# A change to a kernel

A Trainium2 kernel in raw Bass. Each change is traced through the code before it is run; then its result is given, and at the end why.

## The inputs

From the reference program:

~~~python
D_MODEL = 1024
BATCH = 1
SEQ = 512
DEPTH = 2
CHUNK = 64
RMS_EPS = 1e-6
S5_WIDTH = 512
S5_GROUP_CH = 16
S5_GROUPS = S5_WIDTH // S5_GROUP_CH
S5_STATE = 64
ML_HEADS = 4
ML_HEAD_DIM = 128
ML_WIDTH = ML_HEADS * ML_HEAD_DIM
ML_CONV = 4
AB_IN = S5_WIDTH + 3 * ML_WIDTH
AB_OUT = S5_WIDTH + ML_WIDTH
SWA_Q_HEADS = 16
SWA_KV_HEADS = 2
SWA_GROUP = SWA_Q_HEADS // SWA_KV_HEADS
SWA_HEAD_DIM = 64
SWA_WINDOW = 128
SWA_WIN_CHUNKS = SWA_WINDOW // CHUNK
SWA_QKV = (SWA_Q_HEADS + 2 * SWA_KV_HEADS) * SWA_HEAD_DIM
N_REL_BUCKETS = 32
REL_MAX_DIST = 128
D_FF = 2816
FFN_CONV = 3
N_EVEN = (DEPTH + 1) // 2
N_ODD = DEPTH // 2
kernel_name = 'hybrid_s5_mlstm_swa_convffn'
~~~

The reference program's inputs, by name, type and shape:

~~~text
x: float32 [1, 512, 1024]
rel_bias: float32 [32, 16]
norm_mix_g: float32 [2, 1024]
norm_ffn_g: float32 [2, 1024]
norm_final_g: float32 [1024]
ffn_w_up: float32 [2, 1024, 5632]
ffn_conv_w: float32 [2, 3, 2816]
ffn_conv_b: float32 [2, 2816]
ffn_w_down: float32 [2, 2816, 1024]
ab_w_in: float32 [1, 1024, 2048]
s5_log_dt: float32 [1, 32]
s5_a_re: float32 [1, 32, 64]
s5_a_im: float32 [1, 32, 64]
s5_b_re: float32 [1, 32, 64, 16]
s5_b_im: float32 [1, 32, 64, 16]
s5_c_re: float32 [1, 32, 16, 64]
s5_c_im: float32 [1, 32, 16, 64]
s5_d: float32 [1, 512]
s5_w_glu: float32 [1, 512, 512]
ml_conv_w: float32 [1, 4, 512]
ml_conv_b: float32 [1, 512]
ml_w_q: float32 [1, 4, 128, 128]
ml_w_k: float32 [1, 4, 128, 128]
ml_w_gates: float32 [1, 1536, 8]
ml_b_gates: float32 [1, 8]
ml_norm_g: float32 [1, 512]
ab_w_out: float32 [1, 1024, 1024]
swa_w_qkv: float32 [1, 1024, 1280]
swa_b_qkv: float32 [1, 1280]
swa_sinks: float32 [1, 16]
swa_w_o: float32 [1, 1024, 1024]
~~~

## The kernel

This version passes the check below. Parts that the changes do not touch are left out, as marked.

~~~python
from contextlib import ExitStack
import numpy as np
import concourse.bass as bass
from concourse import mybir
P = 128
SEQ = 512
DM = 1024
KB = DM // P
D_FF = 2816
FJ = D_FF // P
HEADS = 4
SB = SEQ // P
# ... lines 13 to 17 left out
QH, AHD, WIN = 16, 64, 64
NC = SEQ // WIN
KW = 2 * WIN + 1
# ... lines 21 to 31 left out
T_DN = [T_UP[0] + 2 * FJ, T_UP[1] + 2 * FJ]
T_QKV = T_DN[0] + 3 * KB
NQKV = 10
T_WO = T_QKV + NQKV
T_END = T_DN[1] + 3 * KB
assert T_WO + KB == T_UP[1] and T_END % 2 == 1
O_IN, O_QK, O_GLU, O_OUT = 0, 16, 24, 28
O_UP = [36, 106]
O_DN = [O_UP[0] + 2 * FJ, O_UP[1] + 2 * FJ]
O_QKV = O_DN[0] + KB
O_WO = O_QKV + NQKV
assert O_WO + KB == O_UP[1]
RAWS, RING = 2, 4
# ... lines 45 to 48 left out
for _n, _w in (("g_mix0", KB), ("g_ffn0", KB), ("g_mix1", KB), ("g_ffn1", KB), ("g_fin", KB),
               ("fw0", 4 * FJ), ("fw1", 4 * FJ), ("mlw", 4 * HEADS), ("mlb", HEADS), ("mlg", HEADS),
               ("bqkv", NQKV), ("sink", QH // 2), ("bgate", 1), ("ddiag", GROUPS),
               ("ldt", PAIRS), ("are", PAIRS), ("aim", PAIRS), ("wg", 12 * 8)):
    _col(_n, _w)
NCOL = sum(w for _, w in COLS.values())
OUT_TILES = [T_YA, T_YA, T_YA + 1, T_YA + 1] + [T_OUT + k for k in range(4)]
# ... lines 56 to 61 stand in the diff
    return t + 1 if t < T_QK else t if t < T_GLU else t - 2
class Steps:
    def __init__(self, sem):
        self.sem, self.n, self.i, self.per = sem, 0, None, 0
    def up(self, ins):
        ins.then_inc(self.sem, 1)
        self.n += 1
    def value(self):
        return self.n if self.i is None else self.i * self.per + self.n
    def enter(self, i, per):
        self.i, self.per, self.base = i, per, self.n
    def leave(self, iters):
        assert self.n - self.base == self.per, (self.n - self.base, self.per)
        self.i, self.n = None, self.base + self.per * iters
def build(nc, wstream, xT, params, bc, consts, band, outT, u_scratch, y_scratch):
# ... lines 77 to 79 left out
    def sem(name):
        return ctx.enter_context(nc.semaphore(name))
# ... lines 82 to 91 left out
    whi = sb("whi", [P, RING, 8 * P], f32r)
    wlo = sb("wlo", [P, RING, 8 * P], f32r)
    xn_at = top[0]
    xhi = sb("xhi", [P, KB, SEQ], f32r)
    xlo = sb("xlo", [P, KB, SEQ], f32r)
# ... lines 97 to 106 left out
    def col(name, j=0, parts=P):
        o = COLS[name][0] + j
        return prm[0:parts, o:o + 1]
    def cols(name, parts=P):
        o, n = COLS[name]
        return prm[0:parts, o:o + n]
    base = top[0]
    end = nc.sbuf_usable_end
    def plan(*items, start=base):
        o, out = start, []
        for name, shape, dt in items:
            out.append(at(name, shape, o, dt))
            o += size(shape)
        assert o <= end, (items[0][0], o - end)
        return out
    h_at = end - size([P, KB, SEQ]) - (end - size([P, KB, SEQ])) % 64
    h = at("h", [P, KB, SEQ], h_at)
    ahi, alo, gpad, cbuf, sbuf, vbuf, abuf = plan(
        ("ahi", [P, FJ, SEQ], f32r), ("alo", [P, FJ, SEQ], f32r), ("gpad", [P, 2 + SEQ], f32),
        ("cbuf", [P, SEQ], f32), ("sbuf", [P, SEQ], f32), ("vbuf", [P, SEQ], f32), ("abuf", [P, SEQ], f32))
    assert base + 2 * size([P, FJ, SEQ]) + 5 * 2112 <= h_at
    F2 = [P, PAIRS, P]
    (fre, fim, gre, gim, m1re, m1im, uc, uperm, xchi, xclo, sigo, xs, ksb) = plan(
# ... lines 130 to 133 left out
    o0 = base + 6 * size(F2) + 3 * 8192
    toep = at("toep", [P, CH, GCH, GROUPS], base + 2 * size(F2))
    xin = at("xin", [P, KB, SEQ], base + 4 * size(F2))
    qT = at("qT", [P, HEADS, SEQ], base + 4 * size(F2))
    kT = at("kT", [P, HEADS, SEQ], base + 5 * size(F2))
    vT = at("vT", [P, HEADS, SEQ], base + 6 * size(F2) + 8192)
    vtok = at("vtok", [P, HEADS, SB, P], base + 6 * size(F2) + 16384)
    yaf = at("yaf", [P, 4, SEQ], base + 6 * size(F2) + 16384)
    ysb = at("ysb", [P, GROUPS, NCH], base + 6 * size(F2) + 24576)
    gsig = at("gsig", [P, 4, SEQ], base + 6 * size(F2) + 24576)
    tail = base + 6 * size(F2) + 6 * 8192 + size([P, 2, PAIRS, NCH + 1]) + 2048
    ebuf, wbuf, hb = plan(
        ("ebuf", [P, SB, SEQ], f32), ("wbuf", [P, 2, SEQ], f32), ("hb", [P, 2, SEQ], f32), start=tail)
    bcp, xpad, cacc, xcf, ptmp, sm = plan(
# ... lines 148 to 150 left out
    q_re, q_im = plan(("q_re", [P, SUP, PAIRS], f32), ("q_im", [P, SUP, PAIRS], f32),
                      start=s5x_at)
    keep_at = s5x_at + 1024
    acol, = plan(("acol", [P, SB, HEADS], f32), start=keep_at)
    qk2, aj2 = plan(("qk2", [P, 2 * PAIRS, SUP], f32), ("aj2", [P, 2 * PAIRS, SUP], f32), start=ssum_at)
# ... lines 156 to 159 left out
    xdiag = [at("xdiag0", XD, base + 6 * size(F2) + 8192), at("xdiag1", XD, xn_at + 8 * 2048)]
    hsq = at("hsq", [P, SEQ], xn_at + 2048)
    dsq = at("dsq", [P, 2, SEQ], xn_at + 2 * 2048)
    g8 = at("g8", [8, SEQ], xn_at + 6 * 2048)
    lf = at("lf", [HEADS, SEQ], xn_at + 7 * 2048)
# ... lines 165 to 176 stand in the diff
    hi_done, lo_done = sem("hi_done"), sem("lo_done")
    tile_used = sem("tile_used")
    out_freed = sem("out_freed")
    params_in, con_in, bc_in, band_in = sem("params_in"), sem("con_in"), sem("bc_in"), sem("band_in")
    x_in = [sem(f"x_in{k}") for k in range(4)]
    consts_set = sem("consts_set")
    pads_set = sem("pads_set")
    sq_done, acc_done = sem("sq_done"), sem("acc_done")
    mean_done, rstd_done, rms_done = sem("mean_done"), sem("rstd_done"), sem("rms_done")
    xhi_done, xlo_done = sem("xhi_done"), sem("xlo_done")
    dve_step, act_step, pool_step = sem("dve_step"), sem("act_step"), sem("pool_step")
    conv_done, silu_done, a_done, ahi_done, alo_done = (sem(n) for n in (
# ... lines 189 to 195 stand in the diff
    dt_done, g_built, lam_sq = sem("dt_done"), sem("g_built"), sem("lam_sq")
    k_ready, k_copied, k_final, toep_clear, toep_built = (sem(n) for n in (
        "k_ready", "k_copied", "k_final", "toep_clear", "toep_built"))
    m1_ready, m1_copied = sem("m1_ready"), sem("m1_copied")
    s5in_ready, s5in_copied, scan_done = sem("s5in_ready"), sem("s5in_copied"), sem("scan_done")
# ... lines 201 to 210 left out
    y_ready, y_copied, y_saved, y_back, gelu_done = (sem(n) for n in (
        "y_ready", "y_copied", "y_saved", "y_back", "gelu_done"))
    gahi_done, galo_done, glu_ready, glusig_done, ya_done = (sem(n) for n in (
        "gahi_done", "galo_done", "glu_ready", "glusig_done", "ya_done"))
    x_back, cdiag_set, xdiag_zero, xdiag_set = (sem(n) for n in (
# ... lines 216 to 223 stand in the diff
    hg_done, pool_out = sem("hg_done"), sem("pool_out")
    block = ctx.enter_context(nc.Block())
    def wait_tile_used(eng, t):
        if isinstance(t, tuple):
            eng.wait_ge(tile_used, t[1] * t[2] + used_count(t[0]))
# ... lines 229 to 232 left out
        else:
            eng.wait_ge(tile_used, used_count(t))
    @block.sync
    def _(sp):
# ... lines 237 to 243 left out
        def load(t, s, need):
            sp.wait_ge(lo_done, need)
            sp.dma_start(raw[:, s, :], wstream[t]).then_inc(raw_in[s], 16)
        def loads(t0, t1):
            with sp.Fori(t0 // 2, t1 // 2) as r:
                need0, need1 = sp.snap(r * 2 - 1), sp.snap(r * 2)
                sp.wait_ge(lo_done, need0)
                sp.dma_start(raw[:, 0, :], pairs_of[r, 0]).then_inc(raw_in[0], 16)
                sp.wait_ge(lo_done, need1)
# ... lines 253 to 256 left out
        sp.wait_ge(out_freed, 4)
# ... lines 258 to 286 left out
        sp.wait_ge(tile_used, used_count(T_DN[0] + 3 * KB - 1))
        sp.dma_start(bandsb[:, :, :], band).then_inc(band_in, 16)
        loads(T_QKV + 5, T_QKV + 7)
        sp.wait_ge(qkv_done, 1)
        sp.dma_start(akd[AHD:P, 0, WIN:], akd[0:AHD, 0, WIN:]).then_inc(kdup_in, 16)
        sp.dma_start(akd[0:AHD, 1, WIN:], akd[AHD:P, 1, WIN:]).then_inc(kdup_in, 16)
# ... lines 293 to 302 left out
    def _(pool):
        steps = Steps(pool_step)
# ... lines 305 to 307 left out
        def settle():
            pool.wait_ge(pool_step, steps.value())
# ... lines 310 to 317 left out
        def add_square(n, m):
# ... lines 319 to 322 left out
            else:
                pool.wait_ge(acc_done, n)
                G.tensor_tensor(ssum[:, :], ssum[:, :], sq[:, m % 2, :], ALU.add).then_inc(acc_done, 1)
# ... lines 326 to 376 left out
        G.tensor_tensor(den, T[0], T[1], ALU.add).then_inc(lam_sq, 1)
# ... lines 378 to 404 left out
        G.tensor_tensor(B[3], B[3], T3[0], ALU.subtract).then_inc(g_built, 1)
# ... lines 406 to 456 left out
        for w in range(2 * NC):
            p4 = pbuf[:, w % 4, :, 0:KW - 1]
            pool.wait_ge(asum_inv, w + 1)
            G.tensor_tensor(p4, p4, st[:, w % 4, 2, :].unsqueeze(2).to_broadcast([P, 4, P]),
                            ALU.mult).then_inc(anorm_done, 1)
# ... lines 462 to 469 left out
    def _(act):
        steps = Steps(act_step)
        A = nc.scalar.activation
        def split_hi(t, i=0, per=0):
            act.wait_ge(raw_in[t % RAWS], i * (8 * per) + 16 * (t // RAWS + 1))
            if t >= RING:
                wait_tile_used(act, (t - RING, i, per) if per else t - RING)
            A(whi[:, t % RING, :], raw[:, t % RAWS, :], ACT.Copy).then_inc(hi_done, 1)
# ... lines 478 to 481 left out
        def root_mean_square(n):
            A(warm[:, :], prm[:, NCOL:NCOL + 1], ACT.Sqrt)
            act.wait_ge(mean_done, n + 1)
            if n:
                act.wait_ge(out_freed, (0, O_IN + 16, O_DN[0], O_WO, O_DN[1])[n])
            A(rstd[:, :], bank[7][:, :], ACT.Sqrt, bias=prm[:, NCOL:NCOL + 1]).then_inc(rms_done, 1)
# ... lines 488 to 490 left out
        A(sm[:, 39, :], cols("ldt"), ACT.Exp).then_inc(dt_done, 1)
        for t in range(RING):
            act.wait_ge(x_in[t], 16)
            for m in (2 * t, 2 * t + 1):
                A(xhi[:, m, :], xin[:, m, :], ACT.Copy, scale=col("g_mix0", m)).then_inc(xhi_done, 1)
# ... lines 496 to 500 left out
        for t in range(16):
            if t:
                split_hi(t + RING)
            if 4 <= t < 8:
# ... lines 505 to 510 left out
                A(xchi[:, m, :], xcf[:, :], ACT.Copy).then_inc(xchi_done, 1)
            if t >= 12:
                m = t - 12
                act.wait_ge(out_freed, t + 1)
                A(sigo[:, m, :], sigo[:, m, :], ACT.Sigmoid).then_inc(sigo_done, 1)
        for b in range(8):
            act.wait_ge(m1_ready, b + 1)
            dst = (m1re if b < 4 else m1im)[:, 4 * (b % 4):4 * (b % 4) + 4, :]
            A(dst, bank[5 + b % 2][:, :].rearrange("p (j q) -> p j q", q=P), ACT.Copy).then_inc(m1_copied, 1)
# ... lines 520 to 526 left out
        for hd in range(HEADS):
            act.wait_ge(vtok_ready, hd + 1)
            A(vtok[:, hd, :, :], bank[6 + hd % 2][:, :].rearrange("p (s v) -> p s v", v=P),
              ACT.Copy).then_inc(vtok_copied, 1)
# ... lines 531 to 533 left out
        A(lf[:, :], lf[:, :], ACT.Exp, scale=-1.0).then_inc(expf_done, 1)
        act.wait_ge(expf_done, 1)
        A(lf[:, :], lf[:, :], ACT.Ln, bias=1.0).then_inc(lnf_done, 1)
        act.wait_ge(sum_rows, 1)
        A(nmrow[:, 1, :], nmrow[:, 1, :], ACT.Exp, scale=-2.0).then_inc(emrow_done, 1)
        act.wait_ge(prep_done, 1)
        act.wait_ge(k_final, 1)
        def decay(hd, s):
# ... lines 542 to 544 left out
            A(ebuf[:, s, P * s:], bank[2][:, P * s:], ACT.Exp, bias=acol[:, s, hd:hd + 1]).then_inc(e_done, 1)
# ... lines 546 to 553 left out
        def head_factor(hd):
            act.wait_ge(hms_added, hd + 1)
            steps.up(A(dsq[:, hd % 2, :], dsq[:, hd % 2, :], ACT.Ln, scale=float(DM // P)))
            act.wait_ge(act_step, steps.value())
            A(dsq[:, hd % 2, :], dsq[:, hd % 2, :], ACT.Exp, scale=-0.5).then_inc(hfac_done, 1)
        def head_hi(hd):
            act.wait_ge(o_scaled, hd + 1)
            A(xhi[:, 4 + hd, :], hb[:, hd % 2, :], ACT.Copy).then_inc(ybhi_done, 1)
        def s5_output(q):
            act.wait_ge(y_ready, q + 1)
            A(ysb[:, 8 * q:8 * q + 8, :],
              bank[q % 2][:, :].rearrange("p (g c) -> p g c", c=NCH), ACT.Copy).then_inc(y_copied, 1)
        def s5_states():
            act.wait_ge(scan_done, 1)
            act.wait_ge(xdiag_zero, 1)
            for half in range(2):
                for r in range(2):
                    A(xdiag[half][0:STATE, r, :, 0, :], xs[0:STATE, r, 8 * half:8 * half + 8, 0:NCH],
                      ACT.Copy).then_inc(xdiag_set, 1)
# ... lines 573 to 593 left out
        for half in range(2):
# ... lines 595 to 597 left out
            for m in (2 * half, 2 * half + 1):
                act.wait_ge(gelu_done, m + 1)
                A(xhi[:, m, :], uperm[:, m, :], ACT.Copy).then_inc(gahi_done, 1)
        for half in range(2):
            split_hi(T_YA + half)
# ... lines 603 to 605 left out
        def gated_hi(m):
            act.wait_ge(out_freed, O_GLU + m + 1)
            A(xhi[:, m, :], yaf[:, m, :], ACT.Copy).then_inc(yahi_done, 1)
# ... lines 609 to 613 left out
        gate(3)
        gated_hi(3)
        for t in (T_GLU, T_GLU + 1):
            split_hi(t + RING)
        def residual_squares(splits, o0, n, g):
# ... lines 619 to 630 stand in the diff
        def mlp(l):
            t0, d0 = T_UP[l], T_DN[l]
            with act.Fori(0, FJ // 2) as i:
                for jj in range(2):
                    j = FJ * l + jj
                    split_hi(t0 + 2 * jj + RING, i, 4)
                    split_hi(t0 + 2 * jj + 1 + RING, i, 4)
# ... lines 638 to 640 left out
                    A(ahi[:, i * 2 + jj, :], abuf[:, :], ACT.Copy).then_inc(ahi_done, 1)
            n = 1 + 2 * l + 1
            def down(i, last):
                for s in range(12):
                    if not (last and s >= 8):
                        split_hi(d0 + s + RING, i, 12)
                    if s % 3 == 2:
                        m = s // 3
                        if last and s == 11:
                            for k in range(POOL_OUT):
                                A(h[:, k, :], h[:, k, :], ACT.Copy, scale=col("g_fin", k)).then_inc(hg_done, 1)
                        act.wait_ge(out_freed, i * 4 + (O_DN[l] + m + 1))
                        square(h[:, i * 4 + s // 3, :], KB * n + s // 3, (s // 3) % 2, i, 4)
                        if l == 0:
                            o = COLS["g_mix1"][0] + m
                            A(xhi[:, i * 4 + m, :], h[:, i * 4 + m, :], ACT.Copy,
# ... lines 657 to 659 left out
                    down(i, False)
            else:
                down(0, False)
                down(1, True)
        residual_squares(OUT_SPLITS, O_OUT, 1, "g_ffn0")
# ... lines 665 to 705 stand in the diff
        root_mean_square(4)
    @block.vector
    def _(dve):
        steps = Steps(dve_step)
        V = nc.vector
        def settle():
            dve.wait_ge(dve_step, steps.value())
        def split_lo(t, i=0, per=0):
            dve.wait_ge(hi_done, i * per + (t + 1))
            V.tensor_tensor(wlo[:, t % RING, :], raw[:, t % RAWS, :], whi[:, t % RING, :].bitcast(f32),
                            ALU.subtract).then_inc(lo_done, 1)
        def operand_lo(src, g, k, m):
            dve.wait_ge(xhi_done, KB * k + m + 1)
            V.scalar_tensor_tensor(out=xlo[:, m, :], in0=src[:, m, :], scalar=col(g, m),
                                   in1=xhi[:, m, :].bitcast(f32), op0=ALU.mult,
                                   op1=ALU.subtract).then_inc(xlo_done, 1)
        def row_factor(n):
            dve.wait_ge(rms_done, n + 1)
# ... lines 724 to 726 left out
        for t in range(RING):
            dve.wait_ge(x_in[t], 16)
            for m in (2 * t, 2 * t + 1):
                dve.wait_ge(xhi_done, m + 1)
                V.scalar_tensor_tensor(out=xlo[:, m, :], in0=xin[:, m, :], scalar=col("g_mix0", m),
                                       in1=xhi[:, m, :].bitcast(f32), op0=ALU.mult,
                                       op1=ALU.subtract).then_inc(xlo_done, 1)
            split_lo(t)
        for m in range(KB):
            dve.wait_ge(sq_done, m + 1)
            if m:
                dve.wait_ge(acc_done, m)
                V.tensor_tensor(ssum[:, :], ssum[:, :], sq[:, m % 2, :], ALU.add).then_inc(acc_done, 1)
# ... lines 740 to 742 left out
        split_lo(RING)
# ... lines 744 to 746 left out
        for t in range(16):
            if t:
                wait_tile_used(dve, max(t, 3))
                split_lo(t + RING)
# ... lines 751 to 754 left out
            if t < 4:
                V.tensor_tensor(uperm[:, m, :].rearrange("p (s c) -> p c s", s=CH),
                                src[:, :].rearrange("p (c s) -> p c s", s=CH),
                                rstd[:, :].rearrange("p (c s) -> p c s", s=CH), ALU.mult).then_inc(out_freed, 1)
            elif t < 8:
                V.tensor_tensor(xpad[:, 3:], src[:, :], rstd[:, :], ALU.mult).then_inc(out_freed, 1)
                dve.wait_ge(out_freed, t + 1)
                if m:
                    dve.wait_ge(xcf_done, m)
                steps.up(V.tensor_scalar(cacc[:, :], xpad[:, 3:], col("mlw", 4 * m + 3), col("mlb", m),
                                         ALU.mult, ALU.add))
                for w in (2, 1, 0):
                    settle()
                    ins = V.scalar_tensor_tensor(out=cacc[:, :], in0=xpad[:, w:w + SEQ],
# ... lines 769 to 774 left out
                V.tensor_tensor(xclo[:, m, :], xcf[:, :], xchi[:, m, :].bitcast(f32),
                                ALU.subtract).then_inc(xclo_done, 1)
            elif t < 12:
                if m == 0:
                    dve.wait_ge(u_saved, 16)
                V.tensor_tensor(vT[:, m, :], src[:, :], rstd[:, :], ALU.mult).then_inc(out_freed, 1)
            else:
                V.tensor_tensor(sigo[:, m, :], src[:, :], rstd[:, :], ALU.mult).then_inc(out_freed, 1)
# ... lines 783 to 804 left out
        for b in range(8):
            dve.wait_ge(qk_ready, b + 1)
            V.tensor_copy((qT if b < 4 else kT)[:, b % 4, :], bank[b % 4][:, :]).then_inc(out_freed, 1)
# ... lines 808 to 811 left out
        V.tensor_scalar(g8[:, :], bank[4][0:8, :], col("bgate", 0, 8), None, ALU.add).then_inc(gates_copied, 1)
        dve.wait_ge(lnf_done, 1)
        steps.up(V.scalar_tensor_tensor(out=lf[:, :], in0=bank[5][0:HEADS, :], scalar=0.0, in1=lf[:, :],
                                        op0=ALU.min, op1=ALU.subtract))
# ... lines 816 to 823 left out
        V.tensor_tensor(nmrow[:, 1, :], lf[:, :], fcum[:, :], ALU.add).then_inc(sum_rows, 1)
# ... lines 825 to 835 left out
        V.tensor_tensor(ksb[0:GCH, :, :], ksb[0:GCH, :, :], skip, ALU.add).then_inc(k_final, 1)
# ... lines 837 to 855 left out
        def head_sum(hd):
            dve.wait_ge(hms_ready, hd + 1)
            dve.wait_ge(floor_done, hd + 1)
            V.tensor_tensor(dsq[:, hd % 2, :], dsq[:, hd % 2, :], bank[3][:, :], ALU.add).then_inc(hms_added, 1)
# ... lines 860 to 863 left out
        def head_lo(hd):
            dve.wait_ge(ybhi_done, hd + 1)
            V.tensor_tensor(xlo[:, 4 + hd, :], hb[:, hd % 2, :], xhi[:, 4 + hd, :].bitcast(f32),
                            ALU.subtract).then_inc(yb_done, 1)
        for m in range(HEADS):
            dve.wait_ge(sigo_done, m + 1)
            steps.up(V.tensor_scalar(sigo[:, m, :], sigo[:, m, :], col("mlg", m), None, ALU.mult))
        settle()
# ... lines 872 to 897 left out
        for m in range(4):
            dve.wait_ge(gahi_done, m + 1)
            V.tensor_tensor(xlo[:, m, :], uperm[:, m, :], xhi[:, m, :].bitcast(f32),
                            ALU.subtract).then_inc(galo_done, 1)
        for half in range(2):
            wait_tile_used(dve, T_YB + half)
            split_lo(T_YA + half)
        def gated_lo(m):
            dve.wait_ge(yahi_done, m + 1)
            V.tensor_tensor(xlo[:, m, :], yaf[:, m, :], xhi[:, m, :].bitcast(f32),
                            ALU.subtract).then_inc(ya_done, 1)
        def gated(m):
            dve.wait_ge(glusig_done, m + 1)
            V.tensor_tensor(yaf[:, m, :].rearrange("p (c s) -> p c s", s=CH),
                            uperm[:, m, :].rearrange("p (s c) -> p c s", s=CH),
                            gsig[:, m, :].rearrange("p (s c) -> p c s", s=CH), ALU.mult).then_inc(out_freed, 1)
# ... lines 914 to 916 left out
        gated_lo(1)
        gated(3)
        gated_lo(2)
        gated_lo(3)
        split_lo(T_GLU + RING)
# ... lines 922 to 928 stand in the diff
                wait_tile_used(dve, tiles[m])
# ... lines 930 to 935 stand in the diff
            row_factor(n)
        def mlp(l):
            t0, d0, fw = T_UP[l], T_DN[l], "fw%d" % l
            V.memset(gpad[:, 0:2], 0.0)
            with dve.Fori(0, FJ // 2) as i:
                steps.enter(i, 4)
                for jj in range(2):
# ... lines 943 to 947 left out
                    split_lo(t0 + 2 * jj + RING, i, 4)
                    V.tensor_tensor(gpad[:, 2:], bank[(O_UP[l] + 2 * jj) % 4][:, :], rstd[:, :],
                                    ALU.mult).then_inc(out_freed, 1)
                    dve.wait_ge(out_freed, i * 4 + (O_UP[l] + 2 * jj + 1))
                    if j:
                        dve.wait_ge(silu_done, i * 2 + j)
                    steps.up(V.tensor_scalar(cbuf[:, :], gpad[:, 2:], tap(2), tap(3), ALU.mult, ALU.add))
                    settle()
                    steps.up(V.scalar_tensor_tensor(out=cbuf[:, :], in0=gpad[:, 1:1 + SEQ], scalar=tap(1),
                                                    in1=cbuf[:, :], op0=ALU.mult, op1=ALU.add))
                    settle()
                    V.scalar_tensor_tensor(out=cbuf[:, :], in0=gpad[:, 0:SEQ], scalar=tap(0),
                                           in1=cbuf[:, :], op0=ALU.mult, op1=ALU.add).then_inc(conv_done, 1)
                    wait_tile_used(dve, (t0 + 2 * jj + 1, i, 4))
                    split_lo(t0 + 2 * jj + 1 + RING, i, 4)
                    V.tensor_tensor(vbuf[:, :], bank[(O_UP[l] + 2 * jj + 1) % 4][:, :], rstd[:, :],
                                    ALU.mult).then_inc(out_freed, 1)
                    dve.wait_ge(out_freed, i * 4 + (O_UP[l] + 2 * jj + 2))
# ... lines 966 to 968 left out
                    V.tensor_tensor(alo[:, i * 2 + jj, :], abuf[:, :], ahi[:, i * 2 + jj, :].bitcast(f32),
                                    ALU.subtract).then_inc(alo_done, 1)
            steps.leave(FJ // 2)
            def down(i, last):
                for s in range(12):
                    wait_tile_used(dve, (d0 + s, i, 12))
                    if not (last and s >= 8):
                        split_lo(d0 + s + RING, i, 12)
                    if s % 3 == 2:
                        m = s // 3
                        V.tensor_tensor(h[:, i * 4 + m, :], h[:, i * 4 + m, :], bank[(O_DN[l] + m) % 4][:, :],
                                        ALU.add).then_inc(out_freed, 1)
                        if l == 0:
                            o = COLS["g_mix1"][0] + m
                            dve.wait_ge(out_freed, i * 4 + (O_DN[0] + m + 1))
                            dve.wait_ge(xhi_done, i * 4 + (2 * KB + m + 1))
                            V.scalar_tensor_tensor(
                                out=xlo[:, i * 4 + m, :], in0=h[:, i * 4 + m, :],
                                scalar=prm[:, bass.ds(i * 4 + o, 1)], in1=xhi[:, i * 4 + m, :].bitcast(f32),
                                op0=ALU.mult, op1=ALU.subtract).then_inc(xlo_done, 1)
# ... lines 989 to 993 left out
                down(1, True)
            dve.wait_ge(out_freed, O_DN[l] + KB)
        dve.wait_ge(x_back, 16)
        residual(OUT_TILES, OUT_SPLITS, O_OUT, "g_ffn0", 1)
        mlp(0)
# ... lines 999 to 1007 stand in the diff
                    r = slice(AHD * f, AHD * f + AHD)
                    ins = V.tensor_tensor(akd[r, f, WIN:], src[r, :], rstd[r, :], ALU.mult)
                    if f == 0:
                        steps.up(ins)
                ins.then_inc(out_freed, 1)
                settle()
                dve.wait_ge(out_freed, O_QKV + 1)
                for f in range(2):
# ... lines 1016 to 1060 stand in the diff
        for m in range(POOL_OUT, KB):
            V.scalar_tensor_tensor(out=outb[:, m, :], in0=h[:, m, :], scalar=col("g_fin", m), in1=rstd[:, :],
                                   op0=ALU.mult, op1=ALU.mult).then_inc(out_done, 1)
    @block.tensor
    def _(pe):
        MM = nc.tensor.matmul
        def block3(dst, slot, b, rhi, rlo, start, stop):
            wh, wl = whi[:, slot, b * P:(b + 1) * P], wlo[:, slot, b * P:(b + 1) * P]
            MM(dst, wh, rhi, start=start, stop=False)
            MM(dst, wh, rlo, start=False, stop=False)
            return MM(dst, wl, rhi, start=False, stop=stop)
        def product(t, o, i=0, per=0, fresh=None, frees=False):
            pe.wait_ge(lo_done, i * per + (t + 1))
            if o >= 4:
                pe.wait_ge(out_freed, i * per + (o - 3))
            for b in range(KB):
                if fresh is not None:
                    pe.wait_ge(fresh[0], fresh[1] + b + 1)
                ins = block3(bank[o % 4][:, :], t % RING, b, xhi[:, b, :], xlo[:, b, :], b == 0, b == KB - 1)
                if frees and b < KB - 1:
                    ins.then_inc(x_free, 1)
            ins.then_inc(tile_used, 1)
        def mean(n):
            pe.wait_ge(acc_done, KB * (n + 1))
            MM(bank[7][:, :], mean_w[:, :], ssum[:, :], start=True, stop=True).then_inc(mean_done, 1)
        def transpose(dst, src, k):
            return nc.tensor.transpose(dst, src, ident[0:k, 0:k])
        pe.wait_ge(consts_set, 1)
        for _ in range(12):
            MM(bank[6][:, 0:P], ones[:, :], ones[:, :], start=True, stop=True)
        for t in range(RING):
            pe.wait_ge(lo_done, t + 1)
            for b in (2 * t, 2 * t + 1):
                pe.wait_ge(xlo_done, b + 1)
                for m in range(4):
                    ins = block3(bank[m][:, :], t, 4 * (b % 2) + m, xhi[:, b, :], xlo[:, b, :],
                                 b == 0, b == KB - 1)
            ins.then_inc(tile_used, 1)
            if t == 2:
                mean(0)
        for t in range(RING, 16):
            pe.wait_ge(lo_done, t + 1)
            if t >= IN_BANKS:
                pe.wait_ge(out_freed, t - IN_BANKS + 1)
            for b in range(KB):
                ins = block3(bank[t % IN_BANKS][:, :], t % RING, b, xhi[:, b, :], xlo[:, b, :],
                             b == 0, b == KB - 1)
            ins.then_inc(tile_used, 1)
        pe.wait_ge(con_in, 16)
        pe.wait_ge(out_freed, 14)
# ... lines 1111 to 1127 left out
        pe.wait_ge(lo_done, T_QK + 1)
        pe.wait_ge(xclo_done, HEADS)
        for b in range(8):
            pe.wait_ge(out_freed, max(O_QK, O_QK + b - 3))
# ... lines 1132 to 1140 left out
        pe.wait_ge(out_freed, O_QK + 8)
# ... lines 1142 to 1146 left out
        MM(bank[5][0:HEADS, :], ident[0:8, HEADS:8], g8[:, :], start=True, stop=True).then_inc(fsel_ready, 1)
# ... lines 1148 to 1159 left out
        def broadcast_row(hd, row):
# ... lines 1161 to 1165 left out
            MM(bank[2 + row][:, :], pick, nmrow[:, row, :], start=True, stop=True).then_inc(
# ... lines 1167 to 1173 left out
        def mean_square(hd):
            pe.wait_ge(hsq_done, hd + 1)
            pe.wait_ge(floor_done, hd + 1)
            MM(bank[3][:, :], mean_w[:, :], hsq[:, :], start=True, stop=True).then_inc(hms_ready, 1)
# ... lines 1178 to 1196 left out
        for hd in range(HEADS):
            for s in range(SB):
# ... lines 1199 to 1206 left out
                MM(bank[NUM_BANK[hd] + 1][:, P * s:], ones[:, :], w, start=s == 0, stop=s == SB - 1).then_inc(w_used, 1)
# ... lines 1208 to 1222 left out
        pe.wait_ge(lo_done, T_YB + 2)
        for b in range(4, KB):
            pe.wait_ge(yb_done, b - 3)
            for m in range(4):
                ins = block3(bank[m][:, :], (T_YB + m // 2) % RING, 4 * (m % 2) + b - 4, xhi[:, b, :],
                             xlo[:, b, :], b == 4, False)
                if b == KB - 1 and m % 2:
                    ins.then_inc(tile_used, 1)
        pe.wait_ge(lo_done, T_GLU + 2)
        for half in range(2):
            pe.wait_ge(galo_done, 2 * (half + 1))
            for m in range(4):
                for b in (2 * half, 2 * half + 1):
                    ins = block3(bank[4 + m][:, :], (T_GLU + m // 2) % RING, 4 * (m % 2) + b, xhi[:, b, :],
                                 xlo[:, b, :], b == 0, b == 3)
                if half:
                    ins.then_inc(glu_ready, 1)
        for m in range(4):
            t = T_YA + m // 2
            pe.wait_ge(lo_done, t + 1)
            for b in range(4):
                if m == 0:
                    pe.wait_ge(ya_done, b + 1)
                ins = block3(bank[m][:, :], t % RING, 4 * (m % 2) + b, xhi[:, b, :], xlo[:, b, :], False, b == 3)
            if m % 2:
                ins.then_inc(tile_used, 1)
        for m in range(4):
            product(T_OUT + m, O_OUT + 4 + m, frees=m == 3)
        def mlp(l):
            for s in range(4):
                product(T_UP[l] + s, O_UP[l] + s, fresh=(xlo_done, KB * (1 + 2 * l)) if s == 0 else None)
                if s == 0:
                    mean(1 + 2 * l)
            with pe.Fori(1, FJ // 2) as i:
                for s in range(4):
                    product(T_UP[l] + s, O_UP[l] + s, i, 4)
            with pe.Fori(0, 2) as i:
                for m in range(4):
                    pe.wait_ge(out_freed, i * 4 + (O_DN[l] + m - 3))
                    for part in range(3):
                        t = T_DN[l] + 3 * m + part
                        pe.wait_ge(lo_done, i * 12 + (t + 1))
                        ks = (range(0, 8), range(8, 15), range(15, FJ))[part]
                        for k in ks:
                            if k == 0 or k == FJ - 2:
                                pe.wait_ge(alo_done, FJ * (l + 1) - (2 if k == 0 else 0))
                            ins = block3(bank[(O_DN[l] + m) % 4][:, :], t % RING, k - ks[0], ahi[:, k, :],
# ... lines 1270 to 1276 stand in the diff
        pe.wait_ge(qkv_done, 2)
        for b in range(2):
            for k in range(4):
# ... lines 1280 to 1322 stand in the diff
        pe.wait_ge(sq_done, KB * 5)
        MM(bank[7][:, :], mean_w[:, :], sq[:, (KB - 1) % 2, :], start=False, stop=True).then_inc(mean_done, 1)
    ctx.close()
def _tile(w):
    k = w.shape[0] // P
# ... lines 1328 to 1332 left out
def _bucket():
    rel = (np.arange(2 * WIN)[None, :] - WIN) - np.arange(WIN)[:, None]
# ... lines 1335 to 1338 left out
def kernel(**inputs):
# ... lines 1340 to 1355 left out
    def mlp(l):
        up = _tiles(a["ffn_w_up"][l])
        out = []
        for j in range(FJ):
            out += [up[j], up[FJ + j]]
        for w in _tiles(a["ffn_w_down"][l]):
            for k0, k1 in ((0, 8), (8, 15), (15, FJ)):
                part = w[:, k0 * P:k1 * P]
                out.append(np.concatenate([part, np.zeros((P, (8 - k1 + k0) * P), f32)], axis=1))
# ... lines 1365 to 1368 left out
    nq = QH * AHD
    order = np.concatenate([np.arange(nq, nq + 4 * AHD), np.arange(nq)])
# ... lines 1371 to 1373 left out
    assert len(stream) == T_END
# ... lines 1375 to 1379 left out
    def put(name, v):
        o, n = COLS[name]
        assert v.shape[1] == n, name
# ... lines 1383 to 1421 left out
~~~

## The check

Each version is built for the chip and then run in the instruction-level simulator with its race detector on. The run must end, and the outputs must be finite and agree with the reference within bounds. A version can fail by a data race, a semaphore race, a deadlock, NaN or inf, wrong values, a read of memory that it has not written, or a refusal by the build. The simulator fills memory that was never written with NaN and refuses most reads of bytes that still belong to an earlier tile. The race detector takes semaphore waits and drains, with what follows from them, as order. Queue order serves between TensorE's matmuls and transposes, except in the row-tile case below; on another engine it does not order a compute instruction's write after an earlier compute instruction's read, whatever the distance. It also counts as data races, when nothing orders them, two engines on one PSUM bank and 32-partition quadrant, reads included; two matmuls from different row tiles of one tiling mode into one bank and quadrant; and two Pool instructions in which different Q7 cores both read or both write the same 16 partitions, the cores being counted from each operand's start partition. A wait on an engine's compute instruction covers its earlier compute instructions. Most reads of SBUF or PSUM bytes last written under another tensor's name are refused, padding included.

## Change 1, to the kernel above

~~~diff
--- before.py
+++ after.py
@@ -56,6 +56,8 @@
 OUT_SPLITS = [None, T_YA + RING, None, T_YA + 1 + RING] + [T_OUT + k + RING for k in range(4)]
 WO_TILES = [T_WO + m for m in range(KB)]
 WO_SPLITS = [T_WO + m + RING for m in range(KB)]
+ITEMS = 2 * KB
+WO_FIRST = {14: range(0, 5), 15: range(5, 10), 16: range(10, 15), 17: range(15, 20), 18: range(20, 24)}
 POOL_OUT = 2
 STORES = [2, 3, 0, 4, 5, 1, 6, 7]
 def used_count(t):
@@ -165,12 +167,12 @@
     fcum = at("fcum", [HEADS, SEQ], xn_at + 14 * 2048)
     arow = at("arow", [HEADS, SEQ], xn_at + 15 * 2048)
     nmrow = at("nmrow", [HEADS, 2, SEQ], ssum_at - 4096)
-    (aq, akd, avT, vwin, bandsb, sbuf2, pbuf, ptb, obuf, st) = plan(
+    (aq, akd, avT, vwin, bandsb, sbuf2, pbuf, ptb, ohi, olo, st) = plan(
         ("aq", [P, 8, SEQ], f32), ("akd", [P, 2, WIN + SEQ], f32), ("avT", [P, WIN + SEQ], f32),
         ("vwin", [P, NC, P], f32), ("bandsb", [P, 8, P], f32), ("sbuf2", [P, 2, 4, KW], f32),
-        ("pbuf", [P, 4, 4, KW], f32), ("ptb", [P, 2, SEQ], f32), ("obuf", [P, 8, SEQ], f32),
-        ("st", [P, 4, 3, 4], f32))
-    assert base + 16384 + 2 * 2304 + 2304 + 2 * 4096 + 8 * 4096 + 16384 <= h_at
+        ("pbuf", [P, 4, 4, KW], f32), ("ptb", [P, 2, SEQ], f32), ("ohi", [P, 8, SEQ], f32r),
+        ("olo", [P, 8, SEQ], f32r), ("st", [P, 4, 3, 4], f32))
+    assert base + 5 * 16384 + 4096 <= h_at
     outb = at("outb", [P, KB, SEQ], base)
     bank = [ctx.enter_context(nc.psum_tensor(f"bank{b}", [P, SEQ], f32)) for b in range(8)]
     raw_in = [sem(f"raw_in{s}") for s in range(RAWS)]
@@ -189,7 +191,7 @@
         "conv_done", "silu_done", "a_done", "ahi_done", "alo_done"))
     u_saved, u_back = sem("u_saved"), sem("u_back")
     s5_recip, prep_done = sem("s5_recip"), sem("prep_done")
-    ybhi_done, oahi_done, oalo_done = sem("ybhi_done"), sem("oahi_done"), sem("oalo_done")
+    ybhi_done, ohi_done, olo_done = sem("ybhi_done"), sem("ohi_done"), sem("olo_done")
     yahi_done = sem("yahi_done")
     mconv_done, xcf_done, xchi_done, xclo_done = (sem(n) for n in ("mconv_done", "xcf_done", "xchi_done", "xclo_done"))
     o_scaled, sigo_done = sem("o_scaled"), sem("sigo_done")
@@ -216,8 +218,8 @@
         "x_back", "cdiag_set", "xdiag_zero", "xdiag_set"))
     kdup_in = sem("kdup_in")
     qkv_done, vwin_ready, vwin_copied = sem("qkv_done"), sem("vwin_ready"), sem("vwin_copied")
-    asc_ready, asc_read, asc_done, aexp_done, anorm_done, apt_ready, apt_copied, ao_ready, ao_copied = (sem(n) for n in (
-        "asc_ready", "asc_read", "asc_done", "aexp_done", "anorm_done", "apt_ready", "apt_copied", "ao_ready", "ao_copied"))
+    asc_ready, asc_read, asc_done, aexp_done, anorm_done, apt_ready, apt_copied, ao_ready = (sem(n) for n in (
+        "asc_ready", "asc_read", "asc_done", "aexp_done", "anorm_done", "apt_ready", "apt_copied", "ao_ready"))
     asum_inv = sem("asum_inv")
     out_done, out_saved = sem("out_done"), sem("out_saved")
     x_free = sem("x_free")
@@ -619,12 +621,12 @@
             for m in range(KB):
                 if m < KB - 1 and splits[m]:
                     split_hi(splits[m])
-                if m == KB - 1:
+                if m == KB - 1 and n == 1:
                     for b in range(KB - 1):
-                        act.wait_ge(x_free, (KB - 1) * (n // 2) + b + 1)
+                        act.wait_ge(x_free, b + 1)
                         A(xhi[:, b, :], h[:, b, :], ACT.Copy, scale=col(g, b)).then_inc(xhi_done, 1)
                 act.wait_ge(out_freed, o0 + m + 1)
-                if m == KB - 1:
+                if m == KB - 1 or n == 3:
                     A(xhi[:, m, :], h[:, m, :], ACT.Copy, scale=col(g, m)).then_inc(xhi_done, 1)
                 square(h[:, m, :], KB * n + m, m % 2)
             split_hi(splits[-1])
@@ -665,41 +667,38 @@
         root_mean_square(1)
         mlp(0)
         root_mean_square(2)
-        for m in range(NQKV):
+        def item_exp(w):
+            act.wait_ge(asc_done, w + 1)
+            if w >= 4:
+                act.wait_ge(apt_ready, w - 3)
+            for j in range(4):
+                ins = A(pbuf[:, w % 4, j, :], sbuf2[:, w % 2, j, :], ACT.Exp, bias=st[:, w % 4, 0, j:j + 1],
+                        accum_out=st[:, w % 4, 1, j:j + 1])
+            ins.then_inc(aexp_done, 1)
+        def item_probs(v):
+            act.wait_ge(apt_ready, v + 1)
+            if v >= 2:
+                act.wait_ge(ao_ready, v - 1)
+            A(ptb[:, v % 2, :], bank[6][:, :], ACT.Copy).then_inc(apt_copied, 1)
+        def item_hi(v):
+            act.wait_ge(ao_ready, v + 1)
+            A(ohi[:, v // 2, 256 * (v % 2):256 * (v % 2) + 256], bank[7][:, 0:256], ACT.Copy).then_inc(ohi_done, 1)
+        for m in range(3):
             split_hi(T_QKV + m + RING)
-        for b in range(2):
-            act.wait_ge(vwin_ready, b + 1)
-            A(vwin[:, 4 * b:4 * b + 4, :], bank[4 + b][:, :].rearrange("p (c v) -> p c v", v=P),
-              ACT.Copy).then_inc(vwin_copied, 1)
-        for w in range(2 * NC + 3):
-            if w < 2 * NC:
-                act.wait_ge(asc_done, w + 1)
-                if w >= 4:
-                    act.wait_ge(apt_ready, w - 3)
-                for j in range(4):
-                    ins = A(pbuf[:, w % 4, j, :], sbuf2[:, w % 2, j, :], ACT.Exp, bias=st[:, w % 4, 0, j:j + 1],
-                            accum_out=st[:, w % 4, 1, j:j + 1])
-                ins.then_inc(aexp_done, 1)
-            if 2 <= w <= 2 * NC + 1:
-                v = w - 2
-                act.wait_ge(apt_ready, v + 1)
-                if v >= 2:
-                    act.wait_ge(ao_ready, v - 1)
-                A(ptb[:, v % 2, :], bank[(6, 0)[v % 2]][:, :], ACT.Copy).then_inc(apt_copied, 1)
-            if w >= 3:
-                v = w - 3
-                c, kv = v // 2, v % 2
-                if v == 2 * NC - 1:
-                    act.wait_ge(ao_copied, v)
-                    for m in range(4):
-                        A(xhi[:, m, :], obuf[:, m, :], ACT.Copy).then_inc(oahi_done, 1)
-                act.wait_ge(ao_ready, v + 1)
-                A(obuf[:, 4 * kv:4 * kv + 4, WIN * c:WIN * (c + 1)],
-                  bank[(7, 1)[v % 2]][:, 0:4 * WIN].rearrange("p (j q) -> p j q", q=WIN),
-                  ACT.Copy).then_inc(ao_copied, 1)
-        act.wait_ge(ao_copied, 2 * NC)
-        for m in range(4, KB):
-            A(xhi[:, m, :], obuf[:, m, :], ACT.Copy).then_inc(oahi_done, 1)
+            if m == 1:
+                for b in range(2):
+                    act.wait_ge(vwin_ready, b + 1)
+                    A(vwin[:, 4 * b:4 * b + 4, :], bank[4 + b][:, :].rearrange("p (c v) -> p c v", v=P),
+                      ACT.Copy).then_inc(vwin_copied, 1)
+        for s in range(ITEMS + 3):
+            if 2 <= s < ITEMS + 2:
+                item_probs(s - 2)
+            if s >= 3:
+                item_hi(s - 3)
+            if s < ITEMS:
+                item_exp(s)
+            if s % 2 and s < 14:
+                split_hi(T_QKV + 3 + s // 2 + RING)
         residual_squares(WO_SPLITS, O_WO, 3, "g_ffn1")
         root_mean_square(3)
         mlp(1)
@@ -922,7 +921,7 @@
         split_lo(T_GLU + 1 + RING)
         def residual(tiles, splits, o0, g, n):
             for m in range(KB):
-                if m == KB - 1:
+                if m == KB - 1 and n == 1:
                     dve.wait_ge(out_freed, o0 + KB - 1)
                     for b in range(KB - 1):
                         operand_lo(h, g, n, b)
@@ -930,6 +929,9 @@
                 if m < KB - 1 and splits[m]:
                     split_lo(splits[m])
                 V.tensor_tensor(h[:, m, :], h[:, m, :], bank[(o0 + m) % 4][:, :], ALU.add).then_inc(out_freed, 1)
+                if m and n == 3:
+                    dve.wait_ge(out_freed, o0 + m)
+                    operand_lo(h, g, n, m - 1)
             dve.wait_ge(out_freed, o0 + KB)
             operand_lo(h, g, n, KB - 1)
             split_lo(splits[-1])
@@ -999,9 +1001,8 @@
         row_factor(2)
         V.memset(akd[:, :, 0:WIN], 0.0)
         steps.up(V.memset(avT[:, 0:WIN], 0.0))
-        for m in range(NQKV):
+        def qkv_tile(m):
             wait_tile_used(dve, T_QKV + m)
-            split_lo(T_QKV + m + RING)
             src = bank[(O_QKV + m) % 4]
             if m == 0:
                 for f in range(2):
@@ -1016,45 +1017,53 @@
                     r = slice(AHD * f, AHD * f + AHD)
                     ins = V.tensor_scalar(akd[r, f, WIN:], akd[r, f, WIN:], col("bqkv")[r, :], None, ALU.add)
                 ins.then_inc(qkv_done, 1)
-                continue
+                return
             dst = avT[:, WIN:] if m == 1 else aq[:, m - 2, :]
             V.tensor_tensor(dst, src[:, :], rstd[:, :], ALU.mult).then_inc(out_freed, 1)
             dve.wait_ge(out_freed, O_QKV + m + 1)
             V.tensor_scalar(dst, dst, col("bqkv", m), None, ALU.add).then_inc(qkv_done, 1)
-        dve.wait_ge(band_in, 16)
-        for kv in range(2):
-            steps.up(V.tensor_copy(sbuf2[:, kv, :, KW - 1], cols("sink")[:, 4 * kv:4 * kv + 4]))
         def scores(w):
-            c, kv = w // 2, w % 2
+            pair, part = w // 2, w % 2
             s4 = sbuf2[:, w % 2, :, 0:KW - 1]
             nmx = st[:, w % 4, 0, :]
             dve.wait_ge(asc_ready, w + 1)
             if w >= 2:
                 dve.wait_ge(aexp_done, w - 1)
+            steps.up(V.tensor_copy(sbuf2[:, w % 2, :, KW - 1], col("sink", pair).to_broadcast([P, 4])))
             V.scalar_tensor_tensor(
                 out=s4, in0=bank[4 + w % 2][:, :].rearrange("p (j k) -> p j k", k=P), scalar=float(AHD) ** -0.5,
-                in1=bandsb[:, 4 * kv:4 * kv + 4, :], op0=ALU.mult, op1=ALU.add).then_inc(asc_read, 1)
+                in1=bandsb[:, pair:pair + 1, :].to_broadcast([P, 4, P]), op0=ALU.mult,
+                op1=ALU.add).then_inc(asc_read, 1)
             dve.wait_ge(asc_read, w + 1)
-            if c == 0:
-                steps.up(V.memset(s4[:, :, 0:WIN], -1e30))
-                settle()
-            if w == 0:
-                settle()
+            if part == 0:
+                steps.up(V.memset(s4[:, 0, 0:WIN], -1e30))
+            settle()
             steps.up(V.tensor_reduce(nmx, sbuf2[:, w % 2, :, :], AX.X, ALU.max))
             settle()
             V.tensor_scalar(nmx, nmx, -1.0, None, ALU.mult).then_inc(asc_done, 1)
         def invert(w):
             dve.wait_ge(aexp_done, w + 1)
             V.reciprocal(st[:, w % 4, 2, :], st[:, w % 4, 1, :]).then_inc(asum_inv, 1)
-        for w in range(2 * NC + 1):
-            if w < 2 * NC:
-                scores(w)
-            if w:
-                invert(w - 1)
-        for m in range(KB):
-            dve.wait_ge(oahi_done, m + 1)
-            V.tensor_tensor(xlo[:, m, :], obuf[:, m, :], xhi[:, m, :].bitcast(f32),
-                            ALU.subtract).then_inc(oalo_done, 1)
+        def item_lo(v):
+            part = slice(256 * (v % 2), 256 * (v % 2) + 256)
+            dve.wait_ge(ohi_done, v + 1)
+            V.tensor_tensor(olo[:, v // 2, part], bank[7][:, 0:256], ohi[:, v // 2, part].bitcast(f32),
+                            ALU.subtract).then_inc(olo_done, 1)
+        for m in range(3):
+            qkv_tile(m)
+            split_lo(T_QKV + m + RING)
+        dve.wait_ge(band_in, 16)
+        for s in range(ITEMS + 4):
+            if 1 <= s < ITEMS + 1:
+                invert(s - 1)
+            if s >= 4:
+                item_lo(s - 4)
+            if s < ITEMS:
+                scores(s)
+            if s % 2 and s < 14:
+                qkv_tile(3 + s // 2)
+            if s and s % 2 == 0 and s <= 14:
+                split_lo(T_QKV + 2 + s // 2 + RING)
         residual(WO_TILES, WO_SPLITS, O_WO, "g_ffn1", 3)
         mlp(1)
         row_factor(4)
@@ -1270,7 +1279,7 @@
                                          alo[:, k, :], k == 0, k == FJ - 1)
                         ins.then_inc(tile_used, 1)
         mlp(0)
-        for m in range(NQKV):
+        for m in range(3):
             product(T_QKV + m, O_QKV + m, fresh=(xlo_done, 2 * KB) if m == 0 else None)
             if m == 0:
                 mean(2)
@@ -1280,43 +1289,78 @@
                 c = 4 * b + k
                 ins = transpose(bank[4 + b][:, k * P:(k + 1) * P], avT[:, c * WIN:c * WIN + P], P)
             ins.then_inc(vwin_ready, 1)
-        pe.wait_ge(vwin_copied, 2)
-        for w in range(2 * NC + 3):
-            if w < 2 * NC:
-                c, kv = w // 2, w % 2
-                if w < 2:
-                    pe.wait_ge(qkv_done, 2 + 4 * (w + 1))
-                    pe.wait_ge(kdup_in, 32)
-                else:
-                    pe.wait_ge(asc_read, w - 1)
+        def item_scores(w):
+            pair, part = w // 2, w % 2
+            if w < 2:
+                pe.wait_ge(vwin_copied, w + 1)
+                pe.wait_ge(kdup_in, 32)
+            else:
+                pe.wait_ge(asc_read, w - 1)
+            pe.wait_ge(qkv_done, pair + 3)
+            for k in range(4):
+                c = 4 * part + k
                 for hf in range(2):
-                    for j in range(4):
-                        r = slice(AHD * hf, AHD * hf + AHD)
-                        ins = MM(bank[4 + w % 2][r, j * P:(j + 1) * P],
-                                 aq[r, 4 * kv + j, WIN * c:WIN * (c + 1)], akd[r, kv, WIN * c:WIN * c + P],
-                                 start=True, stop=True)
-                ins.then_inc(asc_ready, 1)
-            if 2 <= w <= 2 * NC + 1:
-                v = w - 2
-                pe.wait_ge(anorm_done, v + 1)
-                if v >= 2:
-                    pe.wait_ge(apt_copied, v - 1)
-                for j in range(4):
-                    ins = transpose(bank[(6, 0)[v % 2]][:, j * P:(j + 1) * P], pbuf[:, v % 4, j, 0:P], P)
-                ins.then_inc(apt_ready, 1)
-            if w >= 3:
-                v = w - 3
-                c, kv = v // 2, v % 2
-                pe.wait_ge(apt_copied, v + 1)
-                if v >= 2:
-                    pe.wait_ge(ao_copied, v - 1)
-                p4 = ptb[:, v % 2, :].rearrange("p (j f q) -> p j f q", f=2, q=WIN)
+                    r = slice(AHD * hf, AHD * hf + AHD)
+                    ins = MM(bank[4 + w % 2][r, k * P:(k + 1) * P], aq[r, pair, WIN * c:WIN * (c + 1)],
+                             akd[r, pair // 4, WIN * c:WIN * c + P], start=True, stop=True)
+            ins.then_inc(asc_ready, 1)
+        def item_probs(v):
+            pe.wait_ge(anorm_done, v + 1)
+            if v:
+                pe.wait_ge(apt_copied, v)
+            for k in range(4):
+                ins = transpose(bank[6][:, k * P:(k + 1) * P], pbuf[:, v % 4, k, 0:P], P)
+            ins.then_inc(apt_ready, 1)
+        def item_out(v):
+            pair, part = v // 2, v % 2
+            pe.wait_ge(apt_copied, v + 1)
+            if v:
+                pe.wait_ge(olo_done, v)
+            else:
+                pe.wait_ge(rms_done, 3)
+            kv = pair // 4
+            for k in range(4):
                 for hf in range(2):
-                    ins = MM(bank[(7, 1)[v % 2]][AHD * hf:AHD * hf + AHD, 0:4 * WIN],
-                             vwin[:, c, AHD * kv:AHD * kv + AHD], p4[:, :, hf, :], start=True, stop=True)
-                ins.then_inc(ao_ready, 1)
-        for m in range(KB):
-            product(T_WO + m, O_WO + m, fresh=(oalo_done, 0) if m == 0 else None, frees=m == KB - 1)
+                    ins = MM(bank[7][AHD * hf:AHD * hf + AHD, k * WIN:(k + 1) * WIN],
+                             vwin[:, 4 * part + k, AHD * kv:AHD * kv + AHD],
+                             ptb[:, v % 2, k * P + AHD * hf:k * P + AHD * hf + WIN], start=True, stop=True)
+            ins.then_inc(ao_ready, 1)
+        def wo_block(m, b):
+            t, o = T_WO + m, O_WO + m
+            if b == 0:
+                pe.wait_ge(lo_done, t + 1)
+                pe.wait_ge(out_freed, o - 3)
+            pe.wait_ge(olo_done, 2 * b + 2)
+            return block3(bank[o % 4][:, :], t % RING, b, ohi[:, b, :], olo[:, b, :], b == 0, b == KB - 1)
+        for s in range(ITEMS + 3):
+            if s < 14:
+                m = 3 + s // 2
+                t, o = T_QKV + m, O_QKV + m
+                if s % 2 == 0:
+                    pe.wait_ge(lo_done, t + 1)
+                    pe.wait_ge(out_freed, o - 3)
+                for b in range(4 * (s % 2), 4 * (s % 2) + 4):
+                    ins = block3(bank[o % 4][:, :], t % RING, b, xhi[:, b, :], xlo[:, b, :], b == 0, b == KB - 1)
+                if s % 2:
+                    ins.then_inc(tile_used, 1)
+            else:
+                for n in WO_FIRST[s]:
+                    wo_block(n % 4, n // 4)
+            if s < ITEMS:
+                item_scores(s)
+            if 2 <= s < ITEMS + 2:
+                item_probs(s - 2)
+            if s >= 3:
+                item_out(s - 3)
+        for b in range(6, KB):
+            for m in range(4):
+                ins = wo_block(m, b)
+                if b == KB - 1:
+                    ins.then_inc(tile_used, 1)
+        for m in range(4, KB):
+            for b in range(KB):
+                ins = wo_block(m, b)
+            ins.then_inc(tile_used, 1)
         mlp(1)
         pe.wait_ge(acc_done, KB * 5 - 1)
         MM(bank[7][:, :], mean_w[:, :], ssum[:, :], start=True, stop=False)
~~~

### Trace

1. Hunks in order.
- Constants: `ITEMS` = 16; `WO_FIRST` gives block ranges for PE steps 14 to 18.
- Plan: `obuf` becomes `ohi` and `olo` (f32r), with a new assert.
- Semaphores: `ohi_done` and `olo_done` replace `oahi_done` and `oalo_done`; `ao_copied` goes.
- ACT residual: for n = 3, `xhi` is written per m, without `x_free`.
- ACT attention: three early splits, `vwin` copies, then 19 steps of probs, hi, exp and an odd-step `split_hi`.
- DVE residual: for n = 3, `operand_lo` trails by one.
- DVE attention: `qkv_tile`, items by head pair and half of the chunks, `item_lo` from bank 7, 20 steps.
- PE: three QKV products up front, the other seven in halves inside the steps, scores in banks 4/5, probs in bank 6, output in bank 7, WO blocks in banks 0 to 3.

2. Space. Bytes per partition: `aq` 16384, `akd` 4608, `avT` 2304, `vwin` 4096, `bandsb` 4096, `sbuf2` 4128, `pbuf` 8256, `ptb` 4096, `ohi` and `olo` 32768, `st` 192. The sum is 80928, apart from rounding. The new assert bounds 86016, and the MLP assert already holds base + 2·45056 + 10560 = 100672 below `h_at`. The plan fits.

3. Indexing. Does an item see the right band and sink? Formerly `4 * kv + j` selected the head pair; now `pair` runs 0 to 7 with kv = `pair // 4`, and the four slots are chunks `4 * part + k`. The band is broadcast over slots, and the sink column is copied per item before the reduce, with `settle()` between. Chunk 0 occurs only at part 0, slot 0, matching `s4[:, 0, 0:WIN]`. These values agree.

4. Scores operands. `pe.wait_ge(qkv_done, pair + 3)`: pair 0 is tile 2, whose increment makes 3; pair 7 is tile 9, making 10. Banks 4 and 5 wait for `vwin_copied` 1 and 2, later for `asc_read` w-1. `item_out(0)` comes after w = 1 has waited for both `vwin` copies. Closed.

5. Could `pbuf`, `ptb` or `st` be overwritten early? Exp w waits `apt_ready` w-3, so transpose w-4 is complete. `item_probs(v)` on ACT waits `ao_ready` v-1, so the output of v-2 is complete. `scores(w)` waits `aexp_done` w-1, which covers the `st` slot of w-4. Pool's `range(2 * NC)` is also 16 items. No race shows here.

6. Bank 7. ACT reads it for `ohi`, DVE waits `ohi_done` v+1 before reading it, and PE waits `olo_done` v before rewriting it. For v = 0 the wait `rms_done` 3 covers the mean's reader. Engines take turns on the bank. In bank 6, `apt_copied` v guards each rewrite.

7. First and middle steps for progress. At PE step s the output of s-3 needs `olo_done` s-3, from `item_lo(s-4)`, which DVE issues in step s before `scores(s)`. PE has issued `item_scores(s)` by then. DVE `invert(s-1)` needs exp s-1, issued by ACT in its step s-1 after probs s-3 and hi s-4, both fed by PE step s-1. At s = 5 this gives output 2, lo 1, hi 1 and invert 4, with no cycle.

8. Weight tiles, which must be counted. `mlp(0)` splits through T_QKV+3: its `down(i, False)` splits four ahead on both trips. The three early `split_lo(T_QKV + m + RING)` reach T_QKV+6. In the loop, `split_lo(T_QKV + 2 + s // 2 + RING)` runs at s = 2, giving T_QKV+7, at s = 12, giving T_QKV+12, and at s = 14, giving T_QKV+13. The slot reused at s = 2 held T_QKV+3, whose use `qkv_tile(3)` awaited at s = 1, so the overwrite is safe. After the DVE's step 13, `lo_done` stands at T_QKV+13 at most.

9. PE consumers of those tiles. QKV tile m = 7 at s = 8 needs `lo_done` T_QKV+8, given by DVE step 2. Tile 9 at s = 12 needs T_QKV+10, given by step 6. Both are met. For WO, T_WO = T_QKV+10 because `T_WO = T_QKV + NQKV`.

10. PE step 14. `WO_FIRST[14]` is `range(0, 5)`: (m, b) = (0,0), (1,0), (2,0), (3,0), (0,1). Each b = 0 block does `pe.wait_ge(lo_done, t + 1)`. For m = 2 the value is T_QKV+13, met by the split of DVE step 12. For m = 3, t = T_QKV+13 and the wait is for T_QKV+14. Which instruction makes it? Only the split in DVE step 14.

11. Does DVE reach that split? Its step 14 runs `invert(13)`, `item_lo(10)`, `scores(14)`, and only then `split_lo`. `scores(14)` begins with `dve.wait_ge(asc_ready, w + 1)`, that is 15. PE increments `asc_ready` once per item, and the fifteenth comes from `item_scores(14)`, placed after the `WO_FIRST` blocks of the same PE step. PE therefore waits on `lo_done` T_QKV+14 ahead of the instruction that would release DVE, and DVE waits on `asc_ready` 15 ahead of the split that would release PE. Both queues take their waits in program order, so neither can pass. No other engine increments either semaphore in the printed code.

12. Could an omitted line lift `lo_done` by one? `product`'s `lo_done` and `split_lo`'s `hi_done` keep the same `t + 1` convention throughout, and the split of this tile itself is the unreached one. ACT supplies its half at step 13, `split_hi(T_QKV + 13)`, so the high part is not the blocker. The cycle stays.

13. Remaining places, briefly. WO's `out_freed` for m = 3 needs O_WO, supplied by `qkv_tile(9)` at DVE step 13. The removed `x_free` waits for n = 3 are matched by WO reading `ohi` and `olo` instead of `xhi` and `xlo`; the last `xhi` readers are QKV products, followed through `tile_used` and `out_freed`. Block b waits `olo_done` 2b+2, both halves of pair b. Nothing there fails earlier.

14. Weighing. Accesses before step 14 appear ordered. The PE/DVE cycle at step 14 is fixed by program order and holds on every schedule. The forecast is that the run stops there, with PE at the WO block m = 3, b = 0 and DVE at `scores(14)`.

Verdict before the run: it deadlocks (chance of passing: 3 in 100).

### Result

The version deadlocked.

~~~text
DeadlockException: Deadlock detected!
simulate(): machine quiescent with 7 timeline(s) still parked — deadlock:
  Core 0: DVE waits for PE, PE waits for DVE.
  The program has branches, so an instruction said to be still to come may never run.
  Core 0: DVE is stuck at I-3126 (EventSemaphore, just before kernel.py:1032): asc_ready (Sem204) is 14 and must be >= 15. PE I-5770 (Matmult, kernel.py:1304) would add 1, but comes 15 instructions after I-5753, where PE is stuck; 1 more instruction would add to it.
  Core 0: PE is stuck at I-5753 (EventSemaphore, just before kernel.py:1078): lo_done (Sem103) is 108 and must be >= 109. DVE I-3136 (TensorTensor, kernel.py:714) would add 1, but comes 6 instructions after I-3126, where DVE is stuck; 32 more instructions would add to it.
  Core 0: PL is stuck at I-942 (TensorTensor, kernel.py:462): asum_inv (Sem212) is 14 and must be >= 15. DVE I-3138 (Reciprocal, kernel.py:1046) would add 1, but comes 7 instructions after I-3126, where DVE is stuck; 1 more instruction would add to it.
  Core 0: ACT is stuck at I-1772 (EventSemaphore, just before kernel.py:682): apt_ready (Sem209) is 12 and must be >= 13. PE I-5776 (Matmult, kernel.py:1096) would add 1, but comes 20 instructions after I-5753, where PE is stuck; 3 more instructions would add to it.
  Core 0: SP is stuck at I-6703 (FusedRegOps, just before kernel.py:253): lo_done (Sem103) is 108 and must be >= 109. DVE I-3136 (TensorTensor, kernel.py:714) would add 1, but comes 6 instructions after I-3126, where DVE is stuck; 32 more instructions would add to it.
~~~

## Trying a fix

Step 11 found this cycle. DVE I-3126 waits for `asc_ready` 15 while PE I-5753 waits for `lo_done` 109, tile T_QKV+13. PL, ACT and SP stall behind them. A repair must put that `split_lo` ahead of `scores(14)`, keeping PE's early WO blocks.

~~~diff
--- before.py
+++ after.py
@@ -1059,10 +1059,10 @@
             if s >= 4:
                 item_lo(s - 4)
+            if s and s % 2 == 0 and s <= 14:
+                split_lo(T_QKV + 2 + s // 2 + RING)
             if s < ITEMS:
                 scores(s)
             if s % 2 and s < 14:
                 qkv_tile(3 + s // 2)
-            if s and s % 2 == 0 and s <= 14:
-                split_lo(T_QKV + 2 + s // 2 + RING)
         residual(WO_TILES, WO_SPLITS, O_WO, "g_ffn1", 3)
         mlp(1)
~~~

At even s the split needs only ACT's high part from step s-1 and the old tile's use, which `qkv_tile` awaited in DVE step s-1. Neither depends on `scores(s)`, so `lo_done` reaches 109 and PE goes on to `item_scores(14)`. Tile order and counts stay the same. The later WO waits on `olo_done` lie at or behind the steps that supply them. The remaining risk is a race or wrong value after step 14, or in left-out lines. Chance of passing: 87 in 100.

The patched version passed the check.

The run confirms that with even-step splits ahead of `scores(s)` the check ends and passes; the patched version was not run on a chip. The patch cures the fault and keeps every early WO block. The cause's "must put" is too strong: by the code, moving block (3, 0) behind `item_scores(14)` would also do. Moving the splits of steps 2 to 12 was not needed, and makes those `scores` wait for `hi_done` first.

## Why change 1 failed

The deciding rule comes from the code and the message: each queue takes its waits in order, and each needed increment stands behind the other engine's wait. Before the change, DVE issued all ten QKV-phase splits before its first `scores`, and PE issued its WO products only after the last item. A chip would hang too, since the Trainium skill's page on debugging hangs lists an unsatisfiable set of semaphore waits as a cause.

The trace in hindsight. The forecast was right. Step 11 decided it, with step 10 naming the split needed for T_QKV+14. Recounting agrees: step 8's last split before DVE step 14 is DVE step 12's, of T_QKV+12, which leaves `lo_done` at T_QKV+13, where the message has it. The result settles step 12's doubt whether an omitted line could lift `lo_done` by one, and the patched version shows that the rest of the rewrite, steps 2 to 7 and 13, meets the check. Step 8's count for both trips of `down` rests partly on DVE lines left out, and the message bears it out.

To carry over. When work for a later phase is interleaved into a pipelined loop on one engine, check for each semaphore it waits on that the producing instruction does not stand, on its own engine, behind a wait that, directly or through other engines, only a later instruction of the first engine can satisfy.
